# A change to a kernel

A Trainium2 kernel in Tile. Each change is traced through the code before it is run; then its result is given, and at the end why.

## The inputs

From the reference program:

~~~python
D_MODEL = 2048
BATCH = 1
SEQ = 256
DEPTH = 2
DEC_BATCH = 8
DEC_SEQ = 4
PAST_LEN = 2048
PAGE_SIZE = 128
S5_WIDTH = D_MODEL // 2
CONV_WIDTH = D_MODEL - S5_WIDTH
S5_GROUP_CH = 16
S5_GROUPS = S5_WIDTH // S5_GROUP_CH
S5_STATE = 64
IN_COLS = S5_WIDTH + 2 * CONV_WIDTH
CONV_K = 31
D_FF = (11 * D_MODEL) // 4
FFN_K = 3
PE_DIM = 256
LN_EPS = 1e-5
DT_MIN = 1e-3
DT_MAX = 1e-1
ALPHA = (2.0 * DEPTH) ** 0.25
BETA = (8.0 * DEPTH) ** -0.25
kernel_name = "hymba_s5_conformer_convffn_deepnorm_step"
~~~

The reference program's inputs, by name, type and shape:

~~~text
x_prompt: float32 [1, 256, 2048]
x_sample: float32 [8, 4, 2048]
state_s5_re: float32 [2, 8, 64, 64]
state_s5_im: float32 [2, 8, 64, 64]
cache_conv: float32 [2, 8, 30, 1024]
cache_ffn_conv: float32 [2, 8, 2, 11264]
p_prompt: float32 [2, 1, 256, 256]
p_sample: float32 [2, 8, 4, 256]
w_in: float32 [2, 2048, 3072]
s5_lam_re: float32 [2, 64, 64]
s5_lam_im: float32 [2, 64, 64]
s5_log_dt: float32 [2, 64]
s5_b_re: float32 [2, 64, 64, 16]
s5_b_im: float32 [2, 64, 64, 16]
s5_c_re: float32 [2, 64, 16, 64]
s5_c_im: float32 [2, 64, 16, 64]
s5_d: float32 [2, 64, 16]
s5_w_glu: float32 [2, 1024, 1024]
conv_w: float32 [2, 31, 1024]
conv_b: float32 [2, 1024]
conv_ln_g: float32 [2, 1024]
conv_ln_b: float32 [2, 1024]
w_out: float32 [2, 2048, 2048]
ln1_g: float32 [2, 2048]
ln1_b: float32 [2, 2048]
ffn_w_up: float32 [2, 2048, 11264]
ffn_conv_w: float32 [2, 3, 11264]
ffn_conv_b: float32 [2, 11264]
ffn_w_down: float32 [2, 5632, 2048]
ln2_g: float32 [2, 2048]
ln2_b: float32 [2, 2048]
pe_w: float32 [2, 256, 2048]
pe_w_gate: float32 [2, 2048, 2048]
ln3_g: float32 [2, 2048]
ln3_b: float32 [2, 2048]
~~~

## The kernel

This version passes the check below.

~~~python
from contextlib import ExitStack
import concourse.bass as bass
import concourse.tile as tile
from concourse import mybir
from concourse.masks import make_identity
F32 = mybir.dt.float32
F32R = mybir.dt.float32r
I32 = mybir.dt.int32
AF = mybir.ActivationFunctionType
OP = mybir.AluOpType
P = 128
DM = 2048
KD = DM // P
SEQ = 256
NB = 8
NT = 4
TOK = SEQ + NB * NT
DEPTH = 2
GROUPS = 64
ST = 64
CIN = 16
NPAIR = GROUPS // 2
S5C = 8
CVC = 8
CK = 31
FF = 44
FH = (15, 15, 14)
PEK = 2
EPS = 1e-5
ALPHA = (2.0 * DEPTH) ** 0.25
CW = 30 + SEQ + 1
CS = CK - 1 + NT + 1
CBW = CW + NB * CS
STW = CBW - 3
EW = 2 + SEQ + NB * 6
TG = TOK // 3
UB = 8
SB = 8
SPLIT_AHEAD = 2
RAW_BUFS = 4
SUB_BUFS = 5
LO_BUFS = 4
S5_RATE = 2800.0
LOOK = 1
PRM = {}
_o = 0
for _n, _w in (("ln1_g", 16), ("ln1_b", 16), ("ln2_g", 16), ("ln2_b", 16),
               ("conv_b", 8), ("conv_ln_g", 8), ("conv_ln_b", 8), ("s5_d", 8),
               ("ffn_conv_w0", 88), ("ffn_conv_w1", 88), ("ffn_conv_w2", 88), ("ffn_conv_b", 88)):
    PRM[_n] = _o
    _o += _w
NPRM = _o
EPARTS = ((0, 1, 2), (3, 4, 5), (6, 7), (8, 9, 10), (11, 12, 13), (14, 15))
def _order(mat, ms, ks, g):
    ms, ks = list(ms), list(ks)
    out = [(mat, k, m) for k in ks for m in ms[:g]]
    for m in ms[g:]:
        out += [(mat, k, m) for k in ks]
    return out
def layer_phases():
    ph = [("u0", _order("w_in", range(4), range(KD), 4))]
    for j in range(CVC):
        ph.append((f"p{j}", _order("w_in", [8 + j, 16 + j], range(KD), 0)))
        if j == 4:
            ph.append(("u1", _order("w_in", [4, 5], range(KD), 0)))
    ph.append(("u2", _order("w_in", [6], range(KD), 0)))
    ph.append(("u3", _order("w_in", [7], range(KD), 0)))
    ph.append(("oc", _order("w_out", range(KD), range(8, 16), 4)))
    ph.append(("g", _order("s5_w_glu", range(8), range(8), 4)))
    ph.append(("os", _order("w_out", range(KD), range(8), 4)))
    for z, ms in enumerate(EPARTS[:3]):
        ph.append((f"e{z}", _order("pe_w", ms, range(PEK), 0)))
    j0 = 0
    for h, n in enumerate(FH):
        ms = [m for j in range(j0, j0 + n) for m in (j, FF + j)]
        ph.append((f"up{h}", _order("ffn_w_up", ms, range(KD), 4 if h == 0 else 0)))
        ks = list(range(j0, j0 + n))
        dn = [("ffn_w_down", k, m) for m in (0, 1) for k in ks[:-2]]
        dn += [("ffn_w_down", k, m) for m in (0, 1) for k in ks[-2:]]
        dn += _order("ffn_w_down", range(2, KD), ks, 0)
        ph.append((f"dn{h}", dn))
        j0 += n
    for z, ms in enumerate(EPARTS[3:]):
        ph.append((f"e{3 + z}", _order("pe_w", ms, range(PEK), 0)))
    ph.append(("pg", _order("pe_w_gate", range(KD), range(KD), 4)))
    return ph
PHASES = layer_phases()
NBLK = sum(len(b) for _, b in PHASES)
NUNIT = NBLK // UB
assert NUNIT * UB == NBLK
class Core:
    def __init__(self, tc, a, ctx):
        self.tc, self.nc, self.a, self.ctx = tc, tc.nc, a, ctx
        self.bg = []
        self.lz, self.lz_n = None, 0
        self.pos = 0
        self.next_dma = 0
        self.next_hi = 0
        self.next_lo = 0
        self.raw = {}
        self.sub = {}
        self.nblk = DEPTH * NBLK
    def stream_dma(self, upto):
        upto = min(upto, self.nblk // UB - 1)
        while self.next_dma <= upto:
            u = self.next_dma
            t = self.wp.tile([P, UB * P], F32, tag="wraw", name="wraw", bufs=RAW_BUFS)
            self.nc.sync.dma_start(t, self.a["wts"][u])
            self.raw[u] = t
            self.next_dma += 1
    def stream_hi(self, upto):
        upto = min(upto, self.nblk // SB - 1)
        while self.next_hi <= upto:
            s = self.next_hi
            self.stream_dma(s + 1)
            hi = self.wp.tile([P, SB * P], F32R, tag="whi", name="whi", bufs=SUB_BUFS)
            self.nc.scalar.activation(hi, self.raw[s], AF.Copy)
            self.sub[s] = [hi]
            self.next_hi += 1
    def stream_lo(self, upto):
        upto = min(upto, self.nblk // SB - 1)
        while self.next_lo <= upto:
            s = self.next_lo
            self.stream_hi(s)
            lo = self.wp.tile([P, SB * P], F32R, tag="wlo", name="wlo", bufs=LO_BUFS)
            self.nc.vector.tensor_tensor(lo, self.raw.pop(s), self.sub[s][0].bitcast(F32), OP.subtract)
            self.sub[s].append(lo)
            self.next_lo += 1
            self.stream_dma(s + RAW_BUFS)
    def next_block(self):
        s, o = divmod(self.pos, SB)
        if o == 0:
            self.stream_hi(s + SPLIT_AHEAD + 1)
            self.stream_lo(s + SPLIT_AHEAD)
            self.sub.pop(s - 1, None)
            self.tick()
        hi, lo = self.sub[s]
        self.pos += 1
        return hi[:, o * P:(o + 1) * P], lo[:, o * P:(o + 1) * P]
    def start(self, gen, rate):
        b = [gen, rate, 0.0]
        self.bg.append(b)
        return b
    def tick(self):
        for b in list(self.bg):
            b[2] = min(b[2] + b[1], 2 * b[1])
            while b[2] > 0 and self.step(b):
                pass
    def step(self, b):
        try:
            cost = next(b[0])
        except StopIteration:
            if b in self.bg:
                self.bg.remove(b)
            return False
        if cost is None:
            return False
        b[2] -= cost
        return True
    def finish(self, b):
        while b in self.bg:
            self.step(b)
    def pipeline(self, n, stages):
        last = max(d for d, _ in stages)
        for t in range(n + last):
            for d, f in stages:
                if 0 <= t - d < n:
                    f(t - d)
            if t >= last:
                yield
    def lazy(self, gen):
        self.lz, self.lz_n = gen, 0
    def need(self, k):
        while self.lz is not None and self.lz_n <= k + LOOK:
            try:
                next(self.lz)
                self.lz_n += 1
            except StopIteration:
                self.lz = None
    def acc_tile(self):
        return self.ps.tile([P, 512], F32, tag="acc", name="acc", bufs=5)
    def run(self, blocks, xs, evac):
        nc = self.nc
        tot, seen, accs = {}, {}, {}
        for _, k, m in blocks:
            tot[m] = tot.get(m, 0) + 1
            seen[m] = 0
        for _, k, m in blocks:
            hi, lo = self.next_block()
            if m not in accs:
                accs[m] = self.acc_tile()
            out = accs[m][:, :TOK]
            xh, xl = xs(k)
            n = seen[m]
            nc.tensor.matmul(out, hi, xh, start=(n == 0), stop=False)
            nc.tensor.matmul(out, hi, xl, start=False, stop=False)
            nc.tensor.matmul(out, lo, xh, start=False, stop=(n == tot[m] - 1))
            seen[m] += 1
            if seen[m] == tot[m]:
                evac(m, accs.pop(m)[:, :TOK])
    def ln_begin(self, n):
        return {"n": n, "i": 0}
    def ln_tile(self, tag, bufs=1):
        return self.lp.tile([P, TOK], F32, tag=tag, name=tag, bufs=bufs)
    def ln_banks(self, st, n):
        if st["n"] != DM:
            return [self.acc_tile() for _ in range(n)]
        t = self.ps.tile([P, 2, 512], F32, tag="two", name="lnp", bufs=1)
        return [t[:, i] for i in range(n)]
    def ln_acc(self, st, v):
        nc = self.nc
        i = st["i"]
        if i == 0:
            cps = self.ln_banks(st, 1)[0]
            nc.tensor.matmul(cps[:, :TOK], self.ones_1, v, start=True, stop=True)
            st["c"], st["s1"], st["s2"] = self.ln_tile("ln_c"), self.ln_tile("ln_s1"), self.ln_tile("ln_s2")
            nc.scalar.activation(st["c"], cps[:, :TOK], AF.Copy, scale=1.0 / P)
        nc.vector.tensor_tensor(v, v, st["c"], OP.subtract)
        if i == 0:
            nc.scalar.activation(st["s2"], v, AF.Square)
            st["v0"] = v
        else:
            q = self.ln_tile("ln_q", 2)
            nc.scalar.activation(q, v, AF.Square)
            nc.vector.tensor_tensor(st["s1"], st["v0"] if i == 1 else st["s1"], v, OP.add)
            nc.vector.tensor_tensor(st["s2"], st["s2"], q, OP.add)
        st["i"] += 1
    def ln_finish(self, st, fill=None, keep=False):
        nc = self.nc
        fill = fill or (lambda i: None)
        fill(0)
        V = nc.vector
        full, col = (self.ones_d, self.ones_d[:, 0:1]) if st["n"] == DM else (self.ones_v, self.ones_v[:, 0:1])
        b0, b1 = self.ln_banks(st, 2)
        for i, s in enumerate((st["s1"], st["s2"])):
            for z in range(3):
                nc.tensor.matmul(b0[:TG, 3 * i + z:3 * i + z + 1], s[:, TG * z:TG * z + TG], col,
                                 start=True, stop=True)
        nc.tensor.matmul(b1[:, :TOK], full, st["s1"], start=True, stop=True)
        fill(1)
        q, h, y, t = [self.lp.tile([TG, 3], F32, tag=f"ln_n{k}", name=f"ln_n{k}", bufs=1) for k in range(4)]
        yi = self.lp.tile([TG, 3], I32, tag="ln_ni", name="ln_ni", bufs=1)
        V.tensor_copy(q, b0[:TG, 0:3])
        V.tensor_tensor(q, q, q, OP.mult)
        V.scalar_tensor_tensor(q, b0[:TG, 3:6], EPS, q, op0=OP.add, op1=OP.subtract)
        V.tensor_scalar(h, q, 0.5, None, op0=OP.mult)
        V.tensor_scalar(yi, q.bitcast(I32), 1, None, op0=OP.logical_shift_right)
        V.tensor_scalar(yi, yi, -1.0, 1597463007.0, op0=OP.mult, op1=OP.add)
        V.tensor_copy(y, yi.bitcast(F32))
        for _ in range(4):
            V.tensor_tensor(t, y, y, OP.mult)
            V.tensor_tensor(t, t, h, OP.mult)
            V.tensor_scalar(t, t, -1.0, 1.5, op0=OP.mult, op1=OP.add)
            V.tensor_tensor(y, y, t, OP.mult)
        dg = self.lp.tile([TG, 3, TG], F32, tag="ln_dg", name="ln_dg", bufs=1)
        V.tensor_tensor(dg, self.ident[:TG, :TG].rearrange("p (o t) -> p o t", o=1).to_broadcast([TG, 3, TG]),
                        y.rearrange("p (z o) -> p z o", o=1).to_broadcast([TG, 3, TG]), OP.mult)
        nc.tensor.matmul(b0[:, 8:8 + TOK], self.ones_1[:TG], dg.rearrange("p z t -> p (z t)"),
                         start=True, stop=True)
        st["md"], st["r"] = b1[:, :TOK], b0[:, 8:8 + TOK]
        if keep:
            for k, n in (("md", "ln_s1"), ("r", "ln_s2")):
                t = self.ln_tile(n)
                nc.scalar.activation(t, st[k], AF.Copy)
                st[k] = t
        fill(2)
    def ln_sub(self, st, v):
        nc = self.nc
        nc.vector.tensor_tensor(v, v, st["md"], OP.subtract)
    def ln_scale(self, st, v):
        t = self.ln_tile("ln_d", 2)
        self.nc.vector.tensor_tensor(t, v, st["r"], OP.mult)
        return t
    def split_hi(self, k, src, scale=1.0):
        self.nc.scalar.activation(self.xh[k], src, AF.Copy, scale=scale)
    def split_lo(self, k, src, scale=1.0):
        if scale == 1.0:
            self.nc.vector.tensor_tensor(self.xl[k], src, self.xh[k].bitcast(F32), OP.subtract)
        else:
            self.nc.vector.scalar_tensor_tensor(self.xl[k], src, scale, self.xh[k].bitcast(F32),
                                                op0=OP.mult, op1=OP.subtract)
    def split_x(self, k, src, scale=1.0):
        self.split_hi(k, src, scale)
        self.split_lo(k, src, scale)
    def xs(self, k):
        self.need(k)
        return self.xh[k], self.xl[k]
    def prm(self, name, i):
        if name in ("ln3_g", "ln3_b"):
            return self.ln3[:, self.layer, int(name == "ln3_b"), i:i + 1]
        o = PRM[name] + i
        return self.par[:, o:o + 1]
    def ln_layer(self, st, which, fill=None):
        nc = self.nc
        self.ln_finish(st, fill)
        gb = [(self.prm(f"ln{which}_g", m), self.prm(f"ln{which}_b", m)) for m in range(KD)]
        def norm(m):
            t = self.ln_scale(st, self.x32[m])
            g, b = gb[m]
            nc.scalar.activation(self.xh[m], t, AF.Identity, bias=b, scale=g)
            nc.scalar.activation(self.x32[m], t, AF.Identity, bias=b, scale=g)
        def low(m):
            nc.vector.tensor_tensor(self.xl[m], self.x32[m], self.xh[m].bitcast(F32), OP.subtract)
        self.lazy(self.pipeline(KD, ((0, lambda m: self.ln_sub(st, self.x32[m])), (1, norm), (3, low))))
    def setup(self, mp):
        nc, a = self.nc, self.a
        C = DEPTH * NPAIR
        V = nc.vector
        slots = []
        def slot():
            n = len(slots)
            t = mp.tile([P, 2 * TOK], F32, tag="sA" if n % 2 else "sB", name="su", bufs=5)
            slots.append(t)
            return t
        cur = [None, 9]
        def tl(w=C):
            k = -(-w // C)
            if cur[1] + k > 9:
                cur[0], cur[1] = slot(), 0
            o = cur[1] * C
            cur[1] += k
            return cur[0][:, o:o + w]
        par = tl(3 * C)
        nc.sync.dma_start(par, a["s5par"])
        lr, li, ld = par[:, 0:C], par[:, C:2 * C], par[:, 2 * C:3 * C]
        dt, x1, th, em1, s1 = tl(), tl(), tl(), tl(), tl()
        MG = 12582912.0
        def exp_parts(x, y, n, r, acc, si):
            V.tensor_scalar(y, x, -87.0, 88.0, op0=OP.max, op1=OP.min)
            V.tensor_scalar(n, y, 1.4426950408889634, MG, op0=OP.mult, op1=OP.add)
            V.tensor_scalar(n, n, -MG, None, op0=OP.add)
            V.scalar_tensor_tensor(r, n, -0.693145751953125, y, op0=OP.mult, op1=OP.add)
            V.scalar_tensor_tensor(r, n, -1.4286068203094172e-06, r, op0=OP.mult, op1=OP.add)
            V.tensor_scalar(acc, r, 1.0 / 40320.0, None, op0=OP.mult)
            for f in (5040.0, 720.0, 120.0, 24.0, 6.0, 2.0, 1.0):
                V.scalar_tensor_tensor(acc, acc, 1.0 / f, r, op0=OP.add, op1=OP.mult)
            V.tensor_scalar(si.bitcast(I32), n, 127.0, 8388608.0, op0=OP.add, op1=OP.mult)
            return acc, si
        w = [tl() for _ in range(5)]
        p, s = exp_parts(ld, *w)
        V.scalar_tensor_tensor(dt, p, 1.0, s, op0=OP.add, op1=OP.mult)
        V.tensor_tensor(x1, lr, dt, OP.mult)
        V.tensor_tensor(th, li, dt, OP.mult)
        yield 2000.0
        C1 = 0.159149169921875
        C2 = 0.15915494309189535 - C1
        thl, t1, t2, f = tl(), tl(), tl(), tl()
        thr = mp.tile([P, C], F32R, tag="yw", name="thr", bufs=1)
        V.tensor_copy(thr, th)
        thh = thr.bitcast(F32)
        V.tensor_tensor(thl, th, thh, OP.subtract)
        V.tensor_scalar(t1, thh, C1, None, op0=OP.mult)
        V.tensor_scalar(t2, t1, MG, -MG, op0=OP.add, op1=OP.add)
        V.tensor_tensor(t1, t1, t2, OP.subtract)
        V.tensor_scalar(t2, thh, C2, None, op0=OP.mult)
        V.scalar_tensor_tensor(t2, thl, 0.15915494309189535, t2, op0=OP.mult, op1=OP.add)
        V.tensor_tensor(f, t1, t2, OP.add)
        V.tensor_scalar(t2, f, MG, -MG, op0=OP.add, op1=OP.add)
        V.tensor_tensor(f, f, t2, OP.subtract)
        V.tensor_scalar(f, f, 0.49999997, -0.5, op0=OP.min, op1=OP.max)
        V.tensor_scalar(t1, f, 4294967296.0, None, op0=OP.mult)
        V.tensor_copy(self.fint, t1)
        yield 1700.0
        p, s = exp_parts(x1, *w)
        V.scalar_tensor_tensor(self.mag, p, 1.0, s, op0=OP.add, op1=OP.mult)
        V.tensor_tensor(em1, p, s, OP.mult)
        V.tensor_scalar(s1, s, -1.0, None, op0=OP.add)
        V.tensor_tensor(em1, em1, s1, OP.add)
        yield 2000.0
        sn, sh, cm, cs = tl(), tl(), tl(), tl()
        nc.scalar.activation(sn, f, AF.Sin, scale=6.283185307179586)
        nc.scalar.activation(sh, f, AF.Sin, scale=3.141592653589793)
        V.scalar_tensor_tensor(cm, sh, -2.0, sh, op0=OP.mult, op1=OP.mult)
        V.tensor_scalar(cs, cm, 1.0, None, op0=OP.add)
        V.tensor_tensor(self.abr, self.mag, cs, OP.mult)
        V.tensor_tensor(self.abi, self.mag, sn, OP.mult)
        nr, den, qr, qi = tl(), tl(), tl(), tl()
        V.tensor_tensor(nr, em1, cs, OP.mult)
        V.tensor_tensor(nr, nr, cm, OP.add)
        V.tensor_tensor(den, lr, lr, OP.mult)
        V.tensor_tensor(t1, li, li, OP.mult)
        V.tensor_tensor(den, den, t1, OP.add)
        V.reciprocal(den, den)
        V.tensor_tensor(qr, nr, lr, OP.mult)
        V.tensor_tensor(t1, self.abi, li, OP.mult)
        V.tensor_tensor(qr, qr, t1, OP.add)
        V.tensor_tensor(qr, qr, den, OP.mult)
        V.tensor_tensor(qi, self.abi, lr, OP.mult)
        V.tensor_tensor(t1, nr, li, OP.mult)
        V.tensor_tensor(qi, qi, t1, OP.subtract)
        V.tensor_tensor(qi, qi, den, OP.mult)
        yield 2500.0
        tp = self.ps.tile([P, 512], F32, tag="one", name="tp", bufs=1)
        qt = mp.tile([C, 2, P], F32, tag="y5", name="qt", bufs=1)
        for i, q in enumerate((qr, qi)):
            nc.tensor.transpose(tp[:C, i * P:(i + 1) * P], q, self.ident)
        V.tensor_copy(qt, tp[:C, :2 * P].rearrange("p (i x) -> p i x", i=2))
        for i in range(2):
            nc.sync.dma_start(self.q_d[i], qt[:, i])
        assert len(slots) <= 5
        W = S5C * ST
        qg = mp.tile([8, 2, DEPTH, S5C, ST], F32, tag="stack", name="qg", bufs=1)
        for i in range(2):
            src = self.q_d[i].rearrange("(x y) z -> x (y z)", y=4)
            nc.sync.dma_start(qg[:, i].rearrange("g l c p -> g (l c) p"), src.rearrange("x (g p) -> g x p", g=8))
        for l in range(DEPTH):
            bt = [slot()[:, :W] for _ in range(2)]
            qbt = self.ps.tile([P, 2, 512], F32, tag="two", name="qb", bufs=1)
            qb = [qbt[:, i] for i in range(2)]
            for i in range(2):
                nc.sync.dma_start(bt[i], a["s5b"][l, i])
                nc.tensor.matmul(qb[i], self.repl, qg[:, i, l].rearrange("g c p -> g (c p)"), start=True, stop=True)
            bb = [slot()[:, :W] for _ in range(2)]
            w1 = slot()[:, :W]
            V.tensor_tensor(bb[0], qb[0], bt[0], OP.mult)
            V.tensor_tensor(w1, qb[1], bt[1], OP.mult)
            V.tensor_tensor(bb[0], bb[0], w1, OP.subtract)
            yield 1800.0
            V.tensor_tensor(bb[1], qb[0], bt[1], OP.mult)
            V.tensor_tensor(w1, qb[1], bt[0], OP.mult)
            V.tensor_tensor(bb[1], bb[1], w1, OP.add)
            yield 1800.0
            for i in range(2):
                for gs in range(2):
                    bm = slot()[:, :W]
                    V.tensor_scalar(bm, bb[i], self.mask2[:, gs:gs + 1], None, op0=OP.mult)
                    o = (2 * i + gs) * ST
                    nc.sync.dma_start(self.bm_d[l, :, :, o:o + ST].rearrange("c p x -> p c x"),
                                      bm.rearrange("p (c s) -> p c s", c=S5C))
            yield 1400.0
    def tables(self, l):
        nc = self.nc
        for i in range(NPAIR):
            col = l * NPAIR + i
            ph = self.tp.tile([P, TOK], I32, tag="ph", name="ph", bufs=1)
            pc = self.tp.tile([P, TOK], I32, tag="pc", name="pc", bufs=1)
            tb = self.tp.tile([P, 2, TOK], F32, tag="tb", name="tb", bufs=1)
            nc.gpsimd.tensor_tensor(ph, self.tix, self.fint[:, col:col + 1].to_broadcast([P, TOK]), OP.mult)
            nc.gpsimd.tensor_tensor(pc, ph, self.quart.to_broadcast([P, TOK]), OP.add)
            sc = 6.283185307179586 / 4294967296.0
            nc.scalar.activation(tb[:, 1], ph, AF.Sin, scale=sc)
            nc.scalar.activation(tb[:, 0], pc, AF.Sin, scale=sc)
            nc.sync.dma_start(self.tab_d[l, i], tb.rearrange("p a t -> p (a t)"))
            self.tabn[l] = i + 1
            yield 1400.0
    def s5(self, l, mp):
        nc, a = self.nc, self.a
        V, G = nc.vector, nc.gpsimd
        if l == 0:
            yield from self.setup(mp)
        tabs = self.tables(l)
        def tab_upto(i):
            while self.tabn[l] <= min(i, NPAIR - 1):
                next(tabs)
        tab_upto(1)
        fin = mp.tile([P, NPAIR, 2, 9], F32, name="fin", tag="fin")
        h0 = mp.tile([P, NPAIR, 2, NB], F32, name="h0", tag="stb", bufs=2)
        ah = fin[:, :, :, 0:NB]
        hw = mp.tile([P, NPAIR, NB], F32, name="hw", tag="y5")
        nc.sync.dma_start(h0, a["h0"][l])
        sl = slice(l * NPAIR, (l + 1) * NPAIR)
        shp = [P, NPAIR, NB]
        ar = self.abr[:, sl].rearrange("p (c o) -> p c o", o=1).to_broadcast(shp)
        ai = self.abi[:, sl].rearrange("p (c o) -> p c o", o=1).to_broadcast(shp)
        G.tensor_tensor(ah[:, :, 0], h0[:, :, 0], ar, OP.mult)
        G.tensor_tensor(hw, h0[:, :, 1], ai, OP.mult)
        G.tensor_tensor(ah[:, :, 0], ah[:, :, 0], hw, OP.subtract)
        G.tensor_tensor(ah[:, :, 1], h0[:, :, 1], ar, OP.mult)
        G.tensor_tensor(hw, h0[:, :, 0], ai, OP.mult)
        G.tensor_tensor(ah[:, :, 1], ah[:, :, 1], hw, OP.add)
        loads, bus = {}, {}
        def load(i):
            if i >= NPAIR:
                return
            c, q = divmod(i, 4)
            tab_upto(i + 3)
            tb = mp.tile([P, 2, TOK], F32, tag="stb", name="stb", bufs=2)
            nc.sync.dma_start(tb.rearrange("p a t -> p (a t)"), self.tab_d[l, i])
            nc.sync.dma_start(self.bpad[q][32 * q:32 * q + 32], self.bm_d[l, c, 32 * q:32 * q + 32])
            loads[i] = tb
        def decay(i):
            d0 = mp.tile([P, 2 * TOK], F32, tag="sd0", name="sd0", bufs=1)
            col = l * NPAIR + i
            nc.scalar.activation(d0.rearrange("p (r t) -> p r t", r=2),
                                 self.mask01.to_broadcast([P, 2, TOK]), AF.Copy, scale=self.mag[:, col:col + 1])
            return d0
        def inject(i):
            c, q = divmod(i, 4)
            bu = self.ps.tile([P, 2, 512], F32, tag="two", name="bu", bufs=1)
            for r in range(2):
                nc.tensor.matmul(bu[:, r, :TOK], self.bpad[q][:, r * P:(r + 1) * P], self.u32[c],
                                 start=True, stop=True)
            return bu
        def out_mat(c):
            ct = mp.tile([P, 3, P], F32, tag="sct", name="sct", bufs=1)
            nc.sync.dma_start(ct[:, 0:2], a["s5c"][l, c])
            return ct
        def out_neg(ct):
            nc.scalar.activation(ct[:, 2], ct[:, 0], AF.Copy, scale=-1.0)
            nc.scalar.activation(ct[:, 1], ct[:, 1], AF.Copy, scale=-1.0)
        def project(c, ct, hs):
            y = self.ps.tile([P, 512], F32, tag="one", name="y", bufs=1)
            for j, (w, s, r) in enumerate(((0, 1, 0), (1, 1, 1), (1, 0, 0), (2, 0, 1))):
                for z in range(4):
                    nc.tensor.matmul(y[32 * z:32 * z + 32, :TOK], ct[:, w, 32 * z:32 * z + 32],
                                     hs[z][s][:, r], start=(j == 0), stop=(j == 3),
                                     tile_position=(0, 32 * z))
            return y
        def gelu(c, y):
            u = self.u32[c]
            y5 = mp.tile([P, TOK], F32, tag="y5", name="y5", bufs=1)
            w = mp.tile([P, TOK], F32, tag="yw", name="yw", bufs=1)
            V.scalar_tensor_tensor(y5, u, self.prm("s5_d", c), y[:, :TOK], op0=OP.mult, op1=OP.add)
            nc.scalar.activation(w, y5, AF.Square)
            V.tensor_scalar(w, w, 0.044715, 1.0, op0=OP.mult, op1=OP.add)
            V.tensor_tensor(w, w, y5, OP.mult)
            nc.scalar.activation(w, w, AF.Tanh, scale=0.7978845608028654)
            V.scalar_tensor_tensor(u, w, 1.0, y5, op0=OP.add, op1=OP.mult)
            self.gdone.append(c)
        def last(t):
            return t[:, SEQ - 1:TOK:NT]
        load(0)
        load(1)
        d0 = decay(0)
        while 0 not in self.u_ready:
            yield None
        bu = inject(0)
        yield 100.0
        hs, prev = [], None
        for i in range(NPAIR):
            c, q = divmod(i, 4)
            tb = loads.pop(i)
            if q == 0:
                ct = out_mat(c) if prev is None else None
            shp = [P, 2, TOK]
            cosb = tb[:, 0:1].to_broadcast(shp)
            sinb = tb[:, 1:2].to_broadcast(shp)
            A = mp.tile(shp, F32, tag="sA", name="sA", bufs=5)
            B = mp.tile(shp, F32, tag="sB", name="sB", bufs=5)
            V.tensor_tensor(A, bu[:, :, :TOK], cosb, OP.mult)
            V.tensor_tensor(B, bu[:, :, :TOK], sinb, OP.mult)
            V.tensor_tensor(A[:, 0], A[:, 0], B[:, 1], OP.add)
            V.tensor_tensor(A[:, 1], A[:, 1], B[:, 0], OP.subtract)
            first = A[:, :, SEQ:TOK].rearrange("p r (b t) -> p r b t", t=NT)[:, :, :, 0]
            V.tensor_tensor(first, first, ah[:, i], OP.add)
            if i + 1 < NPAIR:
                while (i + 1) // 4 not in self.u_ready:
                    yield None
                bu = inject(i + 1)
            yield 2200.0
            if prev is not None:
                y = project(*prev)
                ct = out_mat(c)
            Af = A.rearrange("p r t -> p (r t)")
            V.tensor_tensor_scan(Af, d0, Af, 0.0, OP.mult, OP.add)
            if i + 1 < NPAIR:
                d0 = decay(i + 1)
            V.tensor_tensor(B, A, cosb, OP.mult)
            V.tensor_tensor(A, A, sinb, OP.mult)
            load(i + 2)
            G.tensor_tensor(fin[:, i, 0], last(B[:, 0]), last(A[:, 1]), OP.subtract)
            G.tensor_tensor(fin[:, i, 1], last(A[:, 0]), last(B[:, 1]), OP.add)
            hs.append((A, B))
            yield 2050.0
            if prev is not None:
                gelu(prev[0], y)
                prev = None
                yield 1400.0
            if q == 3:
                out_neg(ct)
                prev, hs = (c, ct, hs), []
        gelu(prev[0], project(*prev))
        nc.sync.dma_start(a["fin"][l], fin)
    def mixer(self, l, ph):
        nc, a = self.nc, self.a
        V = nc.vector
        with self.tc.tile_pool(name="mx", bufs=1) as mp:
            self.u32 = [mp.tile([P, TOK], F32, name=f"u32_{c}", tag=f"u32_{c}") for c in range(S5C)]
            cvo = [mp.tile([P, TOK], F32, name=f"cvo_{c}", tag=f"cvo_{c}") for c in range(CVC)]
            self.u_ready, self.gdone = set(), []
            scan = self.start(self.s5(l, mp), S5_RATE)
            def ev_u(m, acc):
                nc.scalar.activation(self.u32[m], acc, AF.Copy)
                self.u_ready.add(m)
            self.run(ph["u0"], self.xs, ev_u)
            cst = self.ln_begin(CVC * P)
            stacks, cbuf = {}, {}
            def stack(j):
                cb = cbuf.pop(j)
                d = self.dp.tile([P, CBW], F32, tag="cb_d", name="cb_d", bufs=2)
                nc.sync.dma_start(d, cb)
                out = mp.tile([P, 4, STW], F32, tag="stack", name="stack", bufs=1)
                for s in range(4):
                    nc.sync.dma_start(out[32 * s:32 * s + 32], d[:, s:s + STW].rearrange("(b c) w -> c b w", b=4))
                nc.sync.dma_start(a["convo"][l, j], cb)
                cw = mp.tile([P, 4, 8, 32], F32, tag="cw", name="cw", bufs=1)
                nc.sync.dma_start(cw, a["convw"][l, j])
                stacks[j] = (out, cw)
            def window(t, b, off):
                w = t[:, b, off:off + (NB - 1) * CS + NT]
                return bass.AP(tensor=w.tensor, offset=w.offset, ap=[list(w.ap[0]), [CS, NB], [1, NT]])
            def conv(j):
                st, cw = stacks.pop(j)
                o = self.ps.tile([P, 512], F32, tag="one", name="cvps", bufs=1)
                for k in range(8):
                    for b in range(4):
                        nc.tensor.matmul(o[32 * b:32 * b + 32, :SEQ], cw[:, b, k], st[:, b, 4 * k:4 * k + SEQ],
                                         start=(k == 0), stop=False, tile_position=(0, 32 * b))
                    for b in range(4):
                        nc.tensor.matmul(o[32 * b:32 * b + 32, SEQ:TOK], cw[:, b, k], window(st, b, CW + 4 * k),
                                         start=False, stop=(k == 7), tile_position=(0, 32 * b))
                nc.scalar.activation(cvo[j], o[:, :TOK], AF.Identity, bias=self.prm("conv_b", j))
                self.ln_acc(cst, cvo[j])
            for j in range(CVC):
                cb = mp.tile([P, CBW], F32, tag="cbuf", name="cbuf", bufs=1)
                nc.sync.dma_start(cb, a["convi"][l, j])
                cbuf[j] = cb
                part = {}
                def ev(m, acc):
                    t = mp.tile([P, TOK], F32, tag="cvt", name="cvt", bufs=3)
                    if m < 16:
                        nc.scalar.activation(t, acc, AF.Copy, scale=0.5)
                        part["v"] = t
                        return
                    nc.scalar.activation(t, acc, AF.Tanh, scale=0.5)
                    v = part["v"]
                    V.scalar_tensor_tensor(cb[:, 30:30 + SEQ], t[:, :SEQ], 1.0, v[:, :SEQ],
                                           op0=OP.add, op1=OP.mult)
                    new = cb[:, CW:].rearrange("p (b t) -> p b t", t=CS)[:, :, CK - 1:CK - 1 + NT]
                    V.scalar_tensor_tensor(new, t[:, SEQ:].rearrange("p (b t) -> p b t", t=NT), 1.0,
                                           v[:, SEQ:].rearrange("p (b t) -> p b t", t=NT),
                                           op0=OP.add, op1=OP.mult)
                self.run(ph[f"p{j}"], self.xs, ev)
                if j:
                    conv(j - 1)
                stack(j)
                if j == 4:
                    self.run(ph["u1"], self.xs, ev_u)
            self.run(ph["u2"], self.xs, ev_u)
            conv(CVC - 1)
            self.run(ph["u3"], self.xs, ev_u)
            self.ln_finish(cst, keep=True)
            th = {}
            def c_norm(j):
                t = self.ln_scale(cst, cvo[j])
                nc.scalar.activation(cvo[j], t, AF.Identity, bias=self.prm("conv_ln_b", j),
                                     scale=self.prm("conv_ln_g", j))
                nc.scalar.activation(t, cvo[j], AF.Tanh, scale=0.5)
                th[j] = t
            def c_silu(j):
                V.scalar_tensor_tensor(cvo[j], th.pop(j), 1.0, cvo[j], op0=OP.add, op1=OP.mult)
                self.split_hi(j, cvo[j], 0.5)
            self.lazy(self.pipeline(CVC, ((0, lambda j: self.ln_sub(cst, cvo[j])), (1, c_norm), (2, c_silu),
                                          (3, lambda j: self.split_lo(j, cvo[j], 0.5)))))
            def ev_oc(m, acc):
                V.scalar_tensor_tensor(self.x32[m], self.x32[m], ALPHA, acc, op0=OP.mult, op1=OP.add)
                if m >= 4:
                    while self.gdone:
                        c = self.gdone.pop(0)
                        self.split_x(8 + c, self.u32[c])
            self.run(ph["oc"], lambda k: self.xs(k - 8), ev_oc)
            self.finish(scan)
            while self.gdone:
                c = self.gdone.pop(0)
                self.split_x(8 + c, self.u32[c])
            def ev_g(m, acc):
                t = mp.tile([P, TOK], F32, tag="cvt", name="gt", bufs=3)
                nc.scalar.activation(t, acc, AF.Tanh, scale=0.25)
                V.scalar_tensor_tensor(t, t, 1.0, self.u32[m], op0=OP.add, op1=OP.mult)
                self.split_x(m, t, 0.25)
            self.run(ph["g"], lambda k: self.xs(8 + k), ev_g)
            self.load_p(l)
            st = self.ln_begin(DM)
            def ev_os(m, acc):
                V.tensor_tensor(self.x32[m], self.x32[m], acc, OP.add)
                self.ln_acc(st, self.x32[m])
            self.run(ph["os"], self.xs, ev_os)
        return st
    def load_p(self, l):
        nc = self.nc
        p32 = self.tp.tile([P, PEK, TOK], F32, name="p32", tag="tb", bufs=1)
        nc.sync.dma_start(p32, self.a["pt"][l])
        nc.scalar.activation(self.phi, p32, AF.Copy)
        nc.vector.tensor_tensor(self.plo, p32, self.phi.bitcast(F32), OP.subtract)
    def embed_part(self, ph, z, e):
        self.run(ph[f"e{z}"], lambda k: (self.phi[:, k], self.plo[:, k]),
                 lambda m, acc: self.nc.scalar.activation(e[m % 8], acc, AF.Copy, scale=0.5))
    def ffn(self, l, ph, st, e8):
        nc, a = self.nc, self.a
        V = nc.vector
        with self.tc.tile_pool(name="ff", bufs=1) as fp:
            NH = 2 * max(FH)
            ring = [fp.tile([P, EW], F32, name=f"fe{i}", tag=f"fe{i}") for i in range(3)]
            for t in ring:
                nc.gpsimd.memset(t[:, 0:2], 0.0)
            nh = max(FH)
            hh = [fp.tile([P, TOK], F32R, name=f"hh{i}", tag=f"hh{i}") for i in range(nh)]
            hl = [fp.tile([P, TOK], F32R, name=f"hl{i}", tag=f"hl{i}") for i in range(nh)]
            tabs = self.start(self.tables(l + 1), 300.0) if l + 1 < DEPTH else None
            cnt = [0]
            half = {}
            def samp(t, o, n):
                return t[:, o:o + NB * 6].rearrange("p (b x) -> p b x", x=6)[:, :, :n]
            def ev_up(m, acc):
                e = ring[cnt[0] % 3]
                cnt[0] += 1
                j = m % FF
                z = 2 * (j - j0) + m // FF
                es = e[:, 2 + SEQ:].rearrange("p (b x) -> p b x", x=6)
                nc.gpsimd.tensor_copy(es[:, :, 0:2], cache[:, z])
                nc.scalar.activation(e[:, 2:2 + SEQ], acc[:, :SEQ], AF.Copy)
                nc.scalar.activation(es[:, :, 2:6], acc[:, SEQ:].rearrange("p (b t) -> p b t", t=NT), AF.Copy)
                o = fp.tile([P, EW], F32, tag="fo", name="fo", bufs=3)
                w = EW - 2
                nc.scalar.activation(o[:, :w], e[:, 2:EW], AF.Identity,
                                     bias=self.prm("ffn_conv_b", m), scale=self.prm("ffn_conv_w2", m))
                V.scalar_tensor_tensor(o[:, :w], e[:, 1:EW - 1], self.prm("ffn_conv_w1", m), o[:, :w],
                                       op0=OP.mult, op1=OP.add)
                V.scalar_tensor_tensor(o[:, :w], e[:, 0:EW - 2], self.prm("ffn_conv_w0", m), o[:, :w],
                                       op0=OP.mult, op1=OP.add)
                nc.gpsimd.tensor_copy(stage[:, z, :, 0], e[:, SEQ:EW:6])
                nc.gpsimd.tensor_copy(stage[:, z, :, 1], e[:, SEQ + 1:EW:6])
                if m < FF:
                    half[j] = o
                    return
                g = half.pop(j)
                th = fp.tile([P, EW], F32, tag="fth", name="fth", bufs=3)
                nc.scalar.activation(th[:, :w], g[:, :w], AF.Tanh, scale=0.5)
                V.scalar_tensor_tensor(g[:, :w], th[:, :w], 1.0, g[:, :w], op0=OP.add, op1=OP.mult)
                h = th[:, :TOK]
                V.tensor_tensor(h[:, :SEQ], g[:, :SEQ], o[:, :SEQ], OP.mult)
                V.tensor_tensor(h[:, SEQ:].rearrange("p (b t) -> p b t", t=NT),
                                self.samp4(g), self.samp4(o), OP.mult)
                i = j - j0
                nc.scalar.activation(hh[i], h, AF.Copy, scale=0.5)
                V.scalar_tensor_tensor(hl[i], h, 0.5, hh[i].bitcast(F32), op0=OP.mult, op1=OP.subtract)
            self.ln_layer(st, 1, lambda z: self.embed_part(ph, z, e8))
            st = self.ln_begin(DM)
            def ev_d0(m, acc):
                V.scalar_tensor_tensor(self.x32[m], self.x32[m], ALPHA, acc, op0=OP.mult, op1=OP.add)
            def ev_dn(m, acc):
                V.tensor_tensor(self.x32[m], self.x32[m], acc, OP.add)
                if last:
                    self.ln_acc(st, self.x32[m])
            j0 = 0
            for h, n in enumerate(FH):
                last = h == len(FH) - 1
                cache = fp.tile([P, NH, NB, 2], F32, name="fcache", tag="fcache")
                nc.sync.dma_start(cache[:, :2 * n], a["ffni"][l][:, j0:j0 + n].rearrange("p j g b t -> p (j g) b t"))
                stage = fp.tile([P, NH, 9, 2], F32, name="fstage", tag="fstage")
                self.run(ph[f"up{h}"], self.xs, ev_up)
                nc.sync.dma_start(a["ffno"][l][:, j0:j0 + n].rearrange("p j g b t -> p (j g) b t"), stage[:, :2 * n])
                self.run(ph[f"dn{h}"], lambda k: (hh[k - j0], hl[k - j0]), ev_d0 if h == 0 else ev_dn)
                j0 += n
            if tabs:
                self.finish(tabs)
        return st
    def samp4(self, t):
        w = t[:, SEQ + 2:SEQ + 2 + (NB - 1) * 6 + NT]
        return bass.AP(tensor=w.tensor, offset=w.offset, ap=[list(w.ap[0]), [6, NB], [1, NT]])
    def embed(self, l, ph, st, e8):
        nc, a = self.nc, self.a
        V = nc.vector
        with self.tc.tile_pool(name="pg", bufs=1) as ep:
            e = e8 + [ep.tile([P, TOK], F32, name=f"e{m}", tag=f"e{m}") for m in range(8, KD)]
            self.ln_layer(st, 2, lambda z: self.embed_part(ph, 3 + z, e[8:]))
            st3 = self.ln_begin(DM)
            def ev(m, acc):
                t = ep.tile([P, TOK], F32, tag="et", name="et", bufs=2)
                nc.scalar.activation(t, acc, AF.Tanh, scale=0.5)
                V.scalar_tensor_tensor(t, t, 1.0, e[m], op0=OP.add, op1=OP.mult)
                V.scalar_tensor_tensor(self.x32[m], self.x32[m], ALPHA, t, op0=OP.mult, op1=OP.add)
                self.ln_acc(st3, self.x32[m])
            self.run(ph["pg"], self.xs, ev)
        if l + 1 < DEPTH:
            self.ln_layer(st3, 3)
            return
        self.ln_finish(st3)
        def out(m):
            t = self.ln_scale(st3, self.x32[m])
            nc.scalar.activation(self.x32[m], t, AF.Identity, bias=self.prm("ln3_b", m), scale=self.prm("ln3_g", m))
            nc.sync.dma_start(a["y"][m], self.x32[m])
        for _ in self.pipeline(KD, ((0, lambda m: self.ln_sub(st3, self.x32[m])), (1, out))):
            pass
    def build(self):
        nc, tc, a = self.nc, self.tc, self.a
        ctx = self.ctx
        self.pp = ctx.enter_context(tc.tile_pool(name="pp", bufs=1))
        self.wp = ctx.enter_context(tc.tile_pool(name="wp", bufs=1))
        self.lp = ctx.enter_context(tc.tile_pool(name="lp", bufs=1))
        self.tp = ctx.enter_context(tc.tile_pool(name="tp", bufs=1))
        self.ps = ctx.enter_context(tc.tile_pool(name="ps", bufs=1, space=bass.MemoryType.PSUM))
        self.dp = ctx.enter_context(tc.tile_pool(name="dp", bufs=1, space=bass.MemoryType.DRAM))
        pp = self.pp
        self.x32 = [pp.tile([P, TOK], F32, name=f"x32_{k}") for k in range(KD)]
        self.xh = [pp.tile([P, TOK], F32R, name=f"xh_{k}") for k in range(KD)]
        self.xl = [pp.tile([P, TOK], F32R, name=f"xl_{k}") for k in range(KD)]
        self.ones_v = pp.tile([P, P], F32, name="ones_v")
        self.ones_d = pp.tile([P, P], F32, name="ones_d")
        self.ones_1 = pp.tile([P, P], F32, name="ones_1")
        self.ident = pp.tile([P, P], F32, name="ident")
        self.quart = pp.tile([P, 1], I32, name="quart")
        self.tix = pp.tile([P, TOK], I32, name="tix")
        self.mask01 = pp.tile([P, 1, TOK], F32, name="mask01")
        self.bpad = [pp.tile([P, 256], F32, name=f"bpad{q}") for q in range(4)]
        for k in range(0, 4):
            nc.sync.dma_start(self.x32[k], a["xt"][k])
        self.stream_dma(0)
        for k in range(4, KD):
            nc.sync.dma_start(self.x32[k], a["xt"][k])
        nc.vector.memset(self.ones_v, 1.0 / (CVC * P))
        nc.vector.memset(self.ones_d, 1.0 / DM)
        nc.vector.memset(self.ones_1, 1.0)
        make_identity(nc, self.ident)
        nc.gpsimd.memset(self.quart, 1 << 30)
        nc.gpsimd.iota(self.tix[:, :SEQ], pattern=[[1, SEQ]], base=0, channel_multiplier=0)
        nc.gpsimd.iota(self.tix[:, SEQ:], pattern=[[0, NB], [1, NT]], base=0, channel_multiplier=0)
        nc.gpsimd.memset(self.mask01, 1.0)
        nc.gpsimd.memset(self.mask01[:, 0, 0:1], 0.0)
        nc.gpsimd.memset(self.mask01[:, 0, SEQ:TOK:NT], 0.0)
        for q in range(4):
            nc.gpsimd.memset(self.bpad[q], 0.0)
        self.lazy(self.pipeline(KD, ((0, lambda k: self.split_hi(k, self.x32[k])),
                                     (1, lambda k: self.split_lo(k, self.x32[k])))))
        self.ln3 = pp.tile([P, DEPTH, 2, KD], F32, name="ln3")
        nc.sync.dma_start(self.ln3, a["ln3"])
        self.mask2 = pp.tile([P, 2], F32, name="mask2")
        self.repl = pp.tile([8, P], F32, name="repl")
        nc.sync.dma_start(self.mask2, a["mask2"])
        nc.sync.dma_start(self.repl, a["repl"])
        self.tabn = [0] * DEPTH
        C = DEPTH * NPAIR
        self.mag = pp.tile([P, C], F32, name="mag")
        self.abr = pp.tile([P, C], F32, name="abr")
        self.abi = pp.tile([P, C], F32, name="abi")
        self.fint = pp.tile([P, C], I32, name="fint")
        self.phi = pp.tile([P, PEK, TOK], F32R, name="phi")
        self.plo = pp.tile([P, PEK, TOK], F32R, name="plo")
        self.bm_d = self.dp.tile([DEPTH, S5C, P, 256], F32, name="bm_d")
        self.tab_d = self.dp.tile([DEPTH, NPAIR, P, 2 * TOK], F32, name="tab_d")
        self.q_d = self.dp.tile([2, C, P], F32, name="q_d")
        ph = dict(PHASES)
        for l in range(DEPTH):
            self.layer = l
            self.par = pp.tile([P, NPRM], F32, name="par", tag="par", bufs=1)
            nc.sync.dma_start(self.par, a["prm"][l])
            st = self.mixer(l, ph)
            with tc.tile_pool(name="e8", bufs=1) as ep:
                e8 = [ep.tile([P, TOK], F32, name=f"e{m}", tag=f"e{m}") for m in range(8)]
                st = self.ffn(l, ph, st, e8)
                self.embed(l, ph, st, e8)
        assert self.pos == self.nblk
def hybrid_kernel(tc, a):
    with tc.manual_schedule(), ExitStack() as ctx:
        Core(tc, a, ctx).build()
def _pack(inp):
    import numpy as np
    f = {k: np.asarray(v, dtype=np.float32) for k, v in inp.items()}
    o = {}
    wts = np.empty((DEPTH, NUNIT, P, UB, P), np.float32)
    seq = [b for _, bl in PHASES for b in bl]
    for mat in sorted({b[0] for b in seq}):
        idx = np.array([i for i, b in enumerate(seq) if b[0] == mat])
        ks = np.array([seq[i][1] for i in idx])
        ms = np.array([seq[i][2] for i in idx])
        for l in range(DEPTH):
            w = f[mat][l]
            w = w.reshape(w.shape[0] // P, P, w.shape[1] // P, P).transpose(0, 2, 1, 3)
            wts[l, idx // UB, :, idx % UB, :] = w[ks, ms]
    o["wts"] = wts.reshape(DEPTH * NUNIT, P, UB * P)
    def feat(xp, xs):
        x = np.concatenate([xp.reshape(SEQ, -1), xs.reshape(NB * NT, -1)], 0)
        return np.ascontiguousarray(x.T)
    o["xt"] = feat(f["x_prompt"], f["x_sample"]).reshape(KD, P, TOK)
    o["pt"] = np.stack([feat(f["p_prompt"][l], f["p_sample"][l]).reshape(PEK, P, TOK).transpose(1, 0, 2)
                        for l in range(DEPTH)])
    prm = np.zeros((DEPTH, P, NPRM), np.float32)
    for l in range(DEPTH):
        def put(name, v):
            v = v.reshape(-1, P).T
            prm[l, :, PRM[name]:PRM[name] + v.shape[1]] = v
        for n in ("ln1_g", "ln1_b", "ln2_g", "ln2_b", "conv_b", "conv_ln_g", "conv_ln_b",
                  "ffn_conv_b", "s5_d"):
            put(n, f[n][l])
        for t in range(3):
            put(f"ffn_conv_w{t}", f["ffn_conv_w"][l, t])
    o["prm"] = prm
    o["ln3"] = np.stack([f[n].reshape(DEPTH, KD, P) for n in ("ln3_g", "ln3_b")], 1).transpose(3, 0, 1, 2)
    def st(v):
        return v.reshape(DEPTH, NPAIR, 2, ST).transpose(2, 3, 0, 1).reshape(P, DEPTH * NPAIR)
    ld = np.broadcast_to(f["s5_log_dt"][..., None], (DEPTH, GROUPS, ST))
    o["s5par"] = np.stack([st(f["s5_lam_re"]), st(f["s5_lam_im"]), st(ld)], 1)
    o["s5b"] = np.stack([f[n].reshape(DEPTH, S5C, 8, ST, CIN).transpose(0, 2, 4, 1, 3).reshape(DEPTH, P, S5C * ST)
                         for n in ("s5_b_re", "s5_b_im")], 1)
    c = np.zeros((DEPTH, S5C, 2, ST, 2, 4, 2, CIN), np.float32)
    for i, n in enumerate(("s5_c_re", "s5_c_im")):
        v = f[n].reshape(DEPTH, S5C, 4, 2, CIN, ST)
        for gs in range(2):
            c[:, :, gs, :, i, :, gs, :] = v[:, :, :, gs].transpose(0, 1, 4, 2, 3)
    o["s5c"] = c.reshape(DEPTH, S5C, P, 2, P)
    o["h0"] = np.stack([f[n].reshape(DEPTH, NB, NPAIR, 2, ST).transpose(0, 3, 4, 2, 1).reshape(DEPTH, P, NPAIR, NB)
                        for n in ("state_s5_re", "state_s5_im")], 3)
    cw = np.zeros((DEPTH, CVC, 4, 32, 4, 8, 32), np.float32)
    w = np.zeros((DEPTH, 32, CVC * P), np.float32)
    w[:, :CK] = f["conv_w"]
    w = w.reshape(DEPTH, 8, 4, CVC, 4, 32).transpose(0, 3, 2, 5, 4, 1)
    for i in range(32):
        cw[:, :, :, i, :, :, i] = w[:, :, :, i]
    o["convw"] = cw.reshape(DEPTH, CVC, P, 4, 8, 32)
    cv = np.zeros((DEPTH, CVC, P, CBW), np.float32)
    cc = f["cache_conv"].reshape(DEPTH, NB, CK - 1, CVC, P).transpose(0, 3, 4, 1, 2)
    for b in range(NB):
        cv[..., CW + b * CS:CW + b * CS + CK - 1] = cc[:, :, :, b]
    o["convi"] = cv
    o["ffni"] = f["cache_ffn_conv"].reshape(DEPTH, NB, 2, 2, FF, P).transpose(0, 5, 4, 3, 1, 2)
    m2 = np.zeros((P, 2), np.float32)
    for g in range(8):
        m2[g * CIN:(g + 1) * CIN, g % 2] = 1.0
    o["mask2"] = m2
    rp = np.zeros((8, P), np.float32)
    for g in range(8):
        rp[g, g * CIN:(g + 1) * CIN] = 1.0
    o["repl"] = rp
    return {k: np.ascontiguousarray(v) for k, v in o.items()}
OUTS = {
    "y": (KD, P, TOK),
    "fin": (DEPTH, P, NPAIR, 2, 9),
    "convo": (DEPTH, CVC, P, CBW),
    "ffno": (DEPTH, P, FF, 2, 9, 2),
}
def _unpack(r):
    import numpy as np
    y = r["y"].reshape(DM, TOK)
    yp = np.ascontiguousarray(y[:, :SEQ].T).reshape(1, SEQ, DM)
    ys = np.ascontiguousarray(y[:, SEQ:].T).reshape(NB, NT, DM)
    fin = r["fin"].reshape(DEPTH, 2, ST, NPAIR, 2, 9).transpose(4, 0, 5, 3, 1, 2)
    fin = np.ascontiguousarray(fin).reshape(2, DEPTH, 9, GROUPS, ST)
    co = r["convo"]
    cp = np.ascontiguousarray(co[..., SEQ:SEQ + CK - 1].transpose(0, 3, 1, 2)).reshape(DEPTH, 1, CK - 1, CVC * P)
    cs = co[..., CW:].reshape(DEPTH, CVC, P, NB, CS)[..., NT:NT + CK - 1]
    cs = np.ascontiguousarray(cs.transpose(0, 3, 4, 1, 2)).reshape(DEPTH, NB, CK - 1, CVC * P)
    ff = np.ascontiguousarray(r["ffno"].transpose(0, 4, 5, 3, 2, 1)).reshape(DEPTH, 9, 2, 2 * FF * P)
    return (yp, ys, fin[0][:, :1], fin[1][:, :1], cp, ff[:, :1],
            fin[0][:, 1:], fin[1][:, 1:], cs, ff[:, 1:])
def kernel(**inputs):
    import concourse.bacc as _bacc
    from concourse.bass_utils import run_bass_kernel_spmd as _run
    nc = _bacc.Bacc("TRN2", target_bir_lowering=False, num_devices=1)
    packed = _pack(inputs)
    arrays, a = {}, {}
    for name, v in packed.items():
        arrays[f"in_{name}_dram"] = v
        a[name] = nc.dram_tensor(f"in_{name}_dram", v.shape, F32, kind="ExternalInput").ap()
    for i, (name, shape) in enumerate(OUTS.items()):
        a[name] = nc.dram_tensor(f"out_{i}_dram", shape, F32, kind="ExternalOutput").ap()
    with tile.TileContext(nc) as tc:
        hybrid_kernel(tc, a)
    r = _run(nc, [arrays], core_ids=[0])
    return _unpack({name: r.results[0][f"out_{i}_dram"] for i, name in enumerate(OUTS)})
~~~

## The check

Each version is built for the chip and then run in the instruction-level simulator with its race detector on. The run must end, and the outputs must be finite and agree with the reference within bounds. A version can fail by a data race, a semaphore race, a deadlock, NaN or inf, wrong values, a read of memory that it has not written, or a refusal by the build. The simulator fills memory that was never written with NaN and refuses most reads of bytes that still belong to an earlier tile. Tile gives a tile its slot at its first write; tiles of one tag take their slots in the order in which the code first writes them, while other ready work may be reordered; a deadlock over slots is found when the kernel is built.

## Change 1, to the kernel above

~~~diff
--- before.py
+++ after.py
@@ -40,7 +40,8 @@
 RAW_BUFS = 4
 SUB_BUFS = 5
 LO_BUFS = 4
-S5_RATE = 2800.0
+S5_RATE = 1400.0
+TICK = 4
 LOOK = 1
 PRM = {}
 _o = 0
@@ -133,6 +134,7 @@
             self.stream_hi(s + SPLIT_AHEAD + 1)
             self.stream_lo(s + SPLIT_AHEAD)
             self.sub.pop(s - 1, None)
+        if o % TICK == 0:
             self.tick()
         hi, lo = self.sub[s]
         self.pos += 1
@@ -539,15 +541,16 @@
             B = mp.tile(shp, F32, tag="sB", name="sB", bufs=5)
             V.tensor_tensor(A, bu[:, :, :TOK], cosb, OP.mult)
             V.tensor_tensor(B, bu[:, :, :TOK], sinb, OP.mult)
+            yield 1340.0
             V.tensor_tensor(A[:, 0], A[:, 0], B[:, 1], OP.add)
             V.tensor_tensor(A[:, 1], A[:, 1], B[:, 0], OP.subtract)
             first = A[:, :, SEQ:TOK].rearrange("p r (b t) -> p r b t", t=NT)[:, :, :, 0]
             V.tensor_tensor(first, first, ah[:, i], OP.add)
+            yield 820.0
             if i + 1 < NPAIR:
                 while (i + 1) // 4 not in self.u_ready:
                     yield None
                 bu = inject(i + 1)
-            yield 2200.0
             if prev is not None:
                 y = project(*prev)
                 ct = out_mat(c)
@@ -555,13 +558,14 @@
             V.tensor_tensor_scan(Af, d0, Af, 0.0, OP.mult, OP.add)
             if i + 1 < NPAIR:
                 d0 = decay(i + 1)
+            yield 680.0
             V.tensor_tensor(B, A, cosb, OP.mult)
             V.tensor_tensor(A, A, sinb, OP.mult)
             load(i + 2)
             G.tensor_tensor(fin[:, i, 0], last(B[:, 0]), last(A[:, 1]), OP.subtract)
             G.tensor_tensor(fin[:, i, 1], last(A[:, 0]), last(B[:, 1]), OP.add)
             hs.append((A, B))
-            yield 2050.0
+            yield 1340.0
             if prev is not None:
                 gelu(prev[0], y)
                 prev = None
@@ -601,8 +605,10 @@
                 return bass.AP(tensor=w.tensor, offset=w.offset, ap=[list(w.ap[0]), [CS, NB], [1, NT]])
             def conv(j):
                 st, cw = stacks.pop(j)
-                o = self.ps.tile([P, 512], F32, tag="one", name="cvps", bufs=1)
+                o = self.acc_tile()
                 for k in range(8):
+                    if k % 2:
+                        self.tick()
                     for b in range(4):
                         nc.tensor.matmul(o[32 * b:32 * b + 32, :SEQ], cw[:, b, k], st[:, b, 4 * k:4 * k + SEQ],
                                          start=(k == 0), stop=False, tile_position=(0, 32 * b))
@@ -696,7 +702,7 @@
             nh = max(FH)
             hh = [fp.tile([P, TOK], F32R, name=f"hh{i}", tag=f"hh{i}") for i in range(nh)]
             hl = [fp.tile([P, TOK], F32R, name=f"hl{i}", tag=f"hl{i}") for i in range(nh)]
-            tabs = self.start(self.tables(l + 1), 300.0) if l + 1 < DEPTH else None
+            tabs = self.start(self.tables(l + 1), 150.0) if l + 1 < DEPTH else None
             cnt = [0]
             half = {}
             def samp(t, o, n):
~~~

### Trace

1. The diff in order.
 - `S5_RATE` drops from 2800.0 to 1400.0 and `TICK = 4` is new.
 - `next_block`: `self.tick()` leaves the `o == 0` branch and runs at `o % TICK == 0`.
 - `s5` loop: `yield 2200.0` (after `inject`) becomes `yield 1340.0` after the two A/B multiplies plus `yield 820.0` before `inject`. `yield 680.0` is added after scan and `decay`. `yield 2050.0` becomes 1340.0. Tiles involved: `sA`, `sB`, `sd0`, PSUM tags `two` and `one`.
 - `conv`: `o` moves from tag `one` (1 buffer) to `acc` (5 buffers), with `self.tick()` at odd k.
 - `ffn`: the tables rate drops from 300 to 150.

2. Tick in `next_block`. `SB = 8`, so o = 0 and o = 4 tick. At o = 0 the order is still hi, lo, pop, tick. At o = 4 only the tick runs, and `self.sub[s]` was filled at o = 0 of the same unit. No generator calls `next_block`, so `sub` and `pos` do not move underneath. Per unit the budget is 2 x 1400 = 2800, as before. The cap `2 * b[1]` is 2800, and a positive balance of any size starts a step, so a 2500 cost is not blocked. Closed.

3. Shared tag `stack`. Setup's `qg` and the conv's `out` both use `tag="stack"`, `bufs=1`. Question: can a tick inside `conv` start `qg` while `st` still has reads ahead? That would put the `qg` matmul in front of those reads on TensorE while it waits for the slot. The time must be counted. Setup yields 2000, 1700, 2000, 2500 = 8200, then two layers of 1800 + 1800 + 1400 = 5000, in all 18200. `u0` has 16 x 4 = 64 blocks, so 16 ticks. A step starts when the total spent is below 1400n. `qg` starts with 8200 spent: n = 6. The end of setup comes at 18200 < 19600: n = 14. Both fall inside `u0`. The first `stack(0)` comes after `p0`, and the first `conv(0)` after `p1`. In layer 1 `if l == 0` skips setup. Setup's uses of `sA`/`sB`, `y5`, `yw`, `one` and `two` are likewise over. Closed by the count.

4. First inject. At tick 14 the generator goes through `h0`, `load(0)`, `load(1)`, `decay(0)` and meets `while 0 not in self.u_ready: yield None`. `u0` with g = 4 is ordered by k, so `ev_u(0)` follows block 60, whose tick was the sixteenth. `inject(0)` therefore comes in `p0`, after `u32[0]` is written. Later groups are guarded by `while (i + 1) // 4 not in self.u_ready`, which still stands directly before `inject(i + 1)`. A faster scan through the extra ticks stops there: 32 more ticks per layer cannot pass `u_ready`. Closed.

5. Yield points in the loop. The order of the generator's own instructions is unchanged: multiplies, add, subtract, `first`, inject, project, scan, decay, multiplies, `load`, `fin`, gelu. Only what the main line inserts can differ.
 - `two`: `bu` for i+1 overwrites after both reads of `bu` for i are emitted. The other user, `lnp`, arises for n == DM only: `os` follows `self.finish(scan)`. The layer-0 `st3` tile is read through the lazy pipeline, which `u0` of layer 1 drains via `need` up to k = 15 before `ev_u(0)`, hence before `inject`.
 - `one`: `y` is written by `project`, held across 680 and 1340, and read in `gelu`. The only other in-loop user was `conv`, now gone from the tag. The next `project` is four trips later, after that gelu.
 - `sA`/`sB`, 5 slots: at i = 4 the fifth pair joins the four in `prev`, whose reads are emitted in `project` in that trip before i = 5 writes a sixth. The same holds at i = 28; the last group is projected after the loop.
 - `sd0`: `decay(i + 1)` follows the scan that read `d0`.
 - `stb`, 2 slots: `load(i + 2)` follows the last reads of `tb` i.
 Closed.

6. `conv` in `acc`. Shape `[P, 512]` is one 2 KiB bank, as before; PSUM is acc 5 + two 2 + one 1 = 8 banks. The largest holders are `run` with g = 4 (four tiles) and `ln_finish(cst)` with two. At `conv(j-1)` the preceding `run` has popped every accumulator and emitted its evacuation. Then come `o` and, for j = 0, `cps` from `ln_banks`, both read at once. No background step takes an `acc` tile. So a reused slot always has its old reads earlier in the code; no cycle forms.

7. Accumulation bits. Between k = 0 and k = 7 a tick may emit `inject` or `project` matmuls. The Trainium skill's PSUM page says `first_mm` clears the whole bank in the quadrants written. Those matmuls write the banks of `two` and `one`, never o's bank, so the open conv group keeps its bits. For k = 0, `start` on `:SEQ` clears each quadrant b, and the sample matmul with `start=False` overwrites columns 256..287, then adds for k = 1..7. Any stale bits in the recycled `acc` bank are cleared by those four starts, which cover all four quadrants.

8. SBUF during conv ticks. `conv` reads `st` (`stack`) and `cw`; s5 steps write `sA`, `sB`, `sd0`, `stb`, `sct`, `y5`, `yw`, `fin`, `bpad`, `u32` and, in layer 0, `ph`, `pc`, `tb`. None is shared. `tb` is also `p32`, but `load_p` follows `finish(scan)`. `gelu` rewrites `u32[c]` after the fourth inject of group c has been emitted, and `ev_u` for c ran long before.

9. Termination. `tick` iterates over a copy of `bg`. If the scan ends inside a conv tick, `step` removes it and `finish` does nothing; `gdone` is then drained in `ev_oc` and after it. Nothing inside `s5` calls `tick`, so `next` is not re-entered. For tables at 150, two ticks give the old 300 per unit, and `self.finish(tabs)` completes all 32 before layer 1 reads `tab_d`.

10. Weighing. The riskiest new access is the background step emitted in the middle of `conv`, with `stack` shared with `qg`. The count in step 3 (setup done at tick 14 of 16 in `u0`) closes it, and the separate banks of step 7 close the PSUM side. Dropping `one` from conv removes a contention. No fault remains on the printed lines; the forecast is that the version passes.

Verdict before the run: it passes the check (chance of passing: 92 in 100).

### Result

The version passed the check.

## Why change 1 passed

A near version deadlocked:

~~~text
DeadlockException: Deadlock detected!
Tile sct_2693 (needed by I-2694, InstDMACopy from kernel.py::498) is waiting for a slot of tag 'sct' (without tag= or offset=, a tile's tag is its name) of pool 'mx' (bufs=1); all of that tag's slots are held by sct_2338.
Tile y_2676 (needed by I-2677, InstMatmult from kernel.py::507) is waiting for a slot of tag 'one' of pool 'ps' (bufs=1); all of that tag's slots are held by cvps_2608.
If the tiles on a line above must be live at the same time, raise bufs= for their tag or give some of them another tag.
  line 962, in kernel: with tile.TileContext(nc) as tc:
~~~

From that version to this one:

~~~diff
--- before.py
+++ after.py
@@ -606,5 +606,5 @@
             def conv(j):
                 st, cw = stacks.pop(j)
-                o = self.ps.tile([P, 512], F32, tag="one", name="cvps", bufs=1)
+                o = self.acc_tile()
                 for k in range(8):
                     if k % 2:
~~~

Change 1 puts `self.tick()` inside `conv`, at odd k, while the conv accumulator is still open: its last matmuls come at k = 7 and its only reader, the `activation` into `cvo[j]`, after the loop. Such a tick may resume `s5` and emit `y = project(*prev)`, whose tile has tag `one`, `bufs=1`.

In the near version `cvps` has that same tag. The message shows `y_2676` waiting for the slot held by `cvps_2608`. The y matmuls then stand among the conv's matmuls, and the release of `cvps` needs conv matmuls written after them on the same TensorE queue; y waits for cvps and cvps sits behind y. The other line, `sct_2693` waiting for `sct_2338`, likely follows: `out_mat(c)` comes right after `project`, and the old `ct` is read by those blocked matmuls.

The line that keeps this version right is `o = self.acc_tile()`. Tag `acc` has five buffers, and no step of `s5` or `tables` takes one, so nothing emitted inside the conv waits for the conv's own bank. The deciding rule is in the message: a tile waits until its tag's slot is released. The order of the matmuls on TensorE comes from `tc.manual_schedule()` in `hybrid_kernel`.

On a chip. No chip run of this version is shown, and a pass in the simulator leaves that open.

The trace in hindsight. The forecast was right. Step 5 decided it with "`conv`, now gone from the tag", and step 6 with "No background step takes an `acc` tile"; step 10 only calls it removed contention and ranks the `stack` tag as the riskier place.

False in step 4: "32 more ticks per layer cannot pass `u_ready`". Four odd k in eight convs do give 32, but other ticks doubled as well, so 32 is not all the extra ticks; the guard still holds.

False in step 2, without harm: "`self.sub[s]` was filled at o = 0 of the same unit". That is so for the first unit only; `self.stream_lo(s + SPLIT_AHEAD)` fills every later unit's entry one or two units earlier, so it is still there at o = 4.

Step 3's count stands: 8200 spent gives tick 6, 18200 gives tick 14 of 16. The result settles its doubt over `qg` and the `acc` recycling in step 6.

To carry over. Under `tc.manual_schedule()`, when background work may be emitted between a tile's first write and its last read, check that no tile this work can write there shares a one-buffer tag with it, since the wait then sits ahead of the instructions that would free the slot.
